# A change to a kernel

A Trainium2 kernel in raw Bass. Each change is traced through the code before it is run; then its result is given, and at the end why.

## The inputs

From the reference program:

~~~python
D_MODEL = 1024
BATCH = 1
SEQ = 256
DEPTH = 2
N_MIXERS = 2
N_A_LAYERS = (DEPTH + 1) // 2
N_B_LAYERS = DEPTH // 2
EPS = 1e-6
D_FF = ((8 * D_MODEL // 3 + 127) // 128) * 128
A_DK = 128
A_DV = 128
A_HEADS = D_MODEL // A_DK
A_CONV = 4
A_CHUNK = 64
B_HD = 64
B_HEADS = D_MODEL // B_HD
B_KV_HEADS = 4
B_WINDOW = 128
B_BLOCK = 128
DEPTH_2 = 1
HEAD_DIM = 64
ATTN_Q_HEADS = D_MODEL // (2 * HEAD_DIM)
ATTN_KV_HEADS = ATTN_Q_HEADS // 4
ATTN_GROUP = ATTN_Q_HEADS // ATTN_KV_HEADS
ATTN_WIDTH = ATTN_Q_HEADS * HEAD_DIM
KV_WIDTH = ATTN_KV_HEADS * HEAD_DIM
WINDOW = 128
BLOCK = 128
ROPE_THETA = 500000.0
ROT_DIM = HEAD_DIM // 4
RWKV_HEADS = D_MODEL // (2 * HEAD_DIM)
RWKV_WIDTH = RWKV_HEADS * HEAD_DIM
DECAY_RANK = 64
ICLR_RANK = 64
GATE_RANK = 128
N_BRANCH = 2
D_FF_2 = 4 * D_MODEL
PLE_DIM = 256
NORM_EPS = 1e-6
GN_EPS = 64e-5
O_Q = 0
O_K = O_Q + ATTN_WIDTH
O_V = O_K + KV_WIDTH
O_RWKV = O_V + KV_WIDTH
O_GATE = O_RWKV + RWKV_COLS
_drawn_inputs = setup_inputs
def setup_inputs(seed=0):
    out = dict(first_inputs(seed))
    for name, value in second_inputs(seed + 1).items():
        if name != "x":
            out[name + "_2"] = value
    return out
def setup_inputs(seed=0):
    import zlib
    import numpy as np
    out = dict(_drawn_inputs(seed))
    spreads = {}
    factors = {'ffn1_norm': 3.741,
     'ffn2_norm': 4.946,
     'a_out_norm': 4.998,
     'b_sinks': 8.577,
     'q_norm_2': 8.0,
     'k_norm_2': 8.0,
     'sink_2': 8.0,
     'w2_2': 4.435,
     'k_k_2': 4.038,
     'k_a_2': 3.266,
     'lnx_w_2': 3.857,
     'lnx_b_2': 8.0,
     'norm_ple_2': 26.328,
     'b_b_in': 6.519,
     'b_b_out': 6.877}
    for name, (base, spread) in spreads.items():
        noise = np.random.default_rng([zlib.crc32(name.encode()), seed]).standard_normal(out[name].shape)
        drawn = base * np.exp(spread * noise) if base else spread * noise
        out[name] = __import__('jax').numpy.asarray(drawn.astype(out[name].dtype))
    for name, factor in factors.items():
        out[name] = (out[name] * factor).astype(out[name].dtype)
    return out
~~~

## The kernel

This version passes the check below. Parts that the changes do not touch are left out, as marked.

~~~python
import numpy as np
import concourse.bass as bass
from concourse import mybir
F32 = mybir.dt.float32
F32R = mybir.dt.float32r
U32 = mybir.dt.uint32
ALU = mybir.AluOpType
ACT = mybir.ActivationFunctionType
AX = mybir.AxisListType
P = 128
T = 256
NB = T // P
D = 1024
KD = D // P
# ... lines 15 to 21 left out
LN_EXP = "natural_log_exp_and_others"
# ... lines 23 to 28 left out
CONST_PARTS = [
# ... lines 30 to 33 left out
def _places(parts):
    where, cols = {}, 0
# ... lines 36 to 39 left out
CONST_AT, CONST_COLS = _places(CONST_PARTS)
MASK_AT, MASK_COLS = _places(MASK_PARTS)
def constants():
# ... lines 43 to 59 left out
        for half in (0, 8):
# ... lines 61 to 63 left out
    up, upi, lo, loi = p < f, p <= f, p > f, p >= f
# ... lines 65 to 83 left out
ROWS_A = {}
ROWS_B = {}
def _rows():
    at = 0
# ... lines 88 to 90 left out
        ROWS_A[name] = (at, n)
        at += n
    n_a = at
    at = 0
    for name, n in (("a_w_conv", 96), ("w0_2", 8), ("a0_2", 8), ("r_k_2", 8), ("a_out_norm", 1),
                    ("q_norm_2", 1), ("k_norm_2", 1), ("k_k_2", 4)):
        ROWS_B[name] = (at, n)
        at += n
    return n_a, at
N_ROWS_A, N_ROWS_B = _rows()
JOBS = [("gu0", "narrow", 11), ("down0", "wide", 11), ("a_in", "narrow", 8), ("a_out", "wide", 4),
# ... lines 102 to 112 left out
IN_DMAS = 34
class Map:
    def __init__(self, nc, at, end):
        self.nc, self.at, self.end = nc, at, end
    def take(self, name, shape, dt=F32):
        n = 1
        for x in shape[1:]:
            n *= x
        n *= 1 if dt == mybir.dt.uint8 else 4
        t = self.nc.alloc_sbuf_tensor_at(name, list(shape), dt, offset=self.at)
        self.at += -(-n // 32) * 32
        assert self.at <= self.end, (name, self.at, self.end)
        return t
# ... lines 126 to 132 left out
def repeat(eng, n, body, chain=None, links=0):
# ... lines 134 to 143 left out
    if chain:
        assert chain.n - start == links, (chain.n - start, links)
# ... lines 146 to 149 left out
def build(nc, A, out, stop=None):
# ... lines 151 to 155 left out
    xT = fixed.take("xT", [P, KD, T])
    cst = fixed.take("cst", [P, CONST_COLS])
    msk = fixed.take("msk", [P, MASK_COLS], mybir.dt.uint8)
    cols = fixed.take("cols", [P, 2 * P])
    bcast = fixed.take("bcast", [P, 40])
    p_hi = fixed.take("p_hi", [P, 2, T], F32R)
    p_lo = fixed.take("p_lo", [P, 2, T], F32R)
    ba_raw = fixed.take("ba_raw", [P, KD, 16])
    small = fixed.take("small", [P, 64])
    scratch_at = fixed.at
    sq = fixed.take("sq", [P, KD, T])
    rstd = fixed.take("rstd", [P, T])
    full3 = fixed.take("full3", [P, 3, 2, T])
    h_at = fixed.at
    h_hi = fixed.take("h_hi", [P, KD, T], F32R)
    h_lo = fixed.take("h_lo", [P, KD, T], F32R)
    arena = fixed.at
    end = 229344
    m = Map(nc, arena, end)
    g_hi = m.take("g_hi", [P, NF, T], F32R)
    g_lo = m.take("g_lo", [P, NF, T], F32R)
# ... lines 177 to 186 stand in the diff
        a, b = CONST_AT[name]
        return cst[:, a:b]
    def mask8(name):
        a, b = MASK_AT[name]
        return msk[:, a:b]
    def column(name, i=0):
        if name in ROWS_A:
            return cols[:, ROWS_A[name][0] + i:ROWS_A[name][0] + i + 1]
        return cols[:, P + ROWS_B[name][0] + i:P + ROWS_B[name][0] + i + 1]
    ident = constant("ident")
    ones = constant("ones")
    ones_head = constant("ones_head")
    eps_col = cst[:, CONST_AT["tiny"][0]:CONST_AT["tiny"][0] + 1]
    one_col = cst[:, CONST_AT["tiny"][0] + 3:CONST_AT["tiny"][0] + 4]
    D_ps = nc.alloc_psum_tensor("dense_ps", [P, 4, 512], F32)
    M_ps = nc.alloc_psum_tensor("mixer_ps", [P, 4, 512], F32)
# ... lines 203 to 207 left out
    def alone(eng):
        eng.nop().then_inc(sem("passed"), 1)
# ... lines 210 to 214 left out
    dense_drained = sem("dense_drained")
# ... lines 216 to 221 left out
    h_ready = sem("h_ready")
    h_rounded, cols_ready = sem("h_rounded"), sem("cols_ready")
    act_ready = sem("act_ready")
    g_ready = sem("g_ready")
    x_loaded, const_loaded, in_loaded = sem("x_loaded"), sem("const_loaded"), sem("in_loaded")
# ... lines 227 to 245 left out
    pieces_of = {n: 2 * c if k == "narrow" else c for n, k, c in JOBS}
# ... lines 247 to 253 left out
    BEFORE = {"mixer_a": "down0", "ffn1": "a_out", "ffn2": "down1", "mixer_b": "down2", "ffn3": "b_out",
# ... lines 255 to 263 left out
    x_ready = sem("x_ready")
# ... lines 265 to 271 left out
    def wait_half(eng, job, e):
        if e == 0:
            eng.wait_ge(half_filled, wide_jobs.index(job) + 1)
        else:
            eng.wait_ge(piece_used, PIECE_OF[job] + pieces_of[job])
# ... lines 277 to 292 left out
    m.at = per_group
    o_hi = m.take("o_hi", [P, 8, T], F32R)
    o_lo = m.take("o_lo", [P, 8, T], F32R)
    m.at = per_group
# ... lines 297 to 307 left out
    at = m.at
    inv = m.take("inv_a", [P, 8, P])
    m.at = at
    g_upto = m.take("g_upto", [P, 8, P])
    at = m.at
    inv_t = m.take("inv_t_a", [P, 8, P])
    m.at = at
    v_now = m.take("v_now", [P, HG, T])
    at = m.at
    ly = m.take("ly_a", [P, 8, P])
    m.at = at
    dec_strict = m.take("dec_strict", [P, 8, P])
    m.at = at
    rest = m.take("rest_a", [P, HG, P])
    m.at = at + 8 * P * 4
# ... lines 323 to 358 left out
    def inverse_pe(pe, nt_of, x, xt, y, ready, batch, last, beside=lambda lv: None):
        low, up = slice(64, P), slice(0, 64)
# ... lines 361 to 394 left out
    def inverse_act(act, y, batch, beside=lambda lv: None):
        beside(0)
        for lv in range(1, LEVELS):
            for half in range(2):
                act.wait_ge(y_mm, 14 * batch + 2 * lv + half + 1)
                act.activation(y[:, 4 * half:4 * half + 4, :], banks(half, 1), ACT.Copy).then_inc(y_kept, 1)
            beside(lv)
    def inverse_dve(dve, nt_of, x, xt, batch, last, beside=lambda lv: None):
# ... lines 403 to 429 left out
    def mixer_a_pe(pe, run_narrow, wide):
# ... lines 431 to 444 left out
        pe.wait_ge(dense_drained, 2 + FILL_OF["a_in"] + COUNT_OF["a_in"])
# ... lines 446 to 508 left out
    def mixer_a_act(act, link, narrow, splits):
# ... lines 510 to 534 left out
        act.activation(ba_fm[:, :], M_ps[0:16, 0, 0:T], ACT.Copy).then_inc(ba_kept, 1)
# ... lines 536 to 546 left out
        def group(g):
# ... lines 548 to 551 left out
            act.activation(v_now[:, :, :], qkv[:, bass.ds(4 * g + 16, 4), :], ACT.Copy).then_inc(a_vnow, 1)
# ... lines 553 to 557 left out
            act.activation(k_tok[:, :, :], banks(0, 2), ACT.Copy).then_inc(a_ktok, 1)
# ... lines 559 to 563 left out
            act.activation(state[:, :, :], banks(1, 1), ACT.Copy).then_inc(a_state, 1)
# ... lines 565 to 574 left out
    def mixer_a_pool(pool):
        def group(g):
# ... lines 577 to 579 left out
            pool.tensor_copy(inv_t[:, :, :], over_mid(ident, 8)).then_inc(a_init, 1)
# ... lines 581 to 589 left out
    def mixer_a_dve(dve, link, narrow, splits, split_act):
# ... lines 591 to 593 left out
        split_act(ba_raw[:, :, :], ba_hi[:, :, 0:16], ba_lo[:, :, 0:16]).then_inc(ba_ready, 1)
        def conv(c, q):
# ... lines 596 to 604 left out
            last.then_inc(dense_drained, 1)
            dve.wait_ge(dense_drained, 2 + f0 + c + 1)
            dve.nop().then_inc(a_conv, 1)
        narrow("a_in", conv, 2, 0, 6)
        def z(c, q):
            dve.wait_ge(a_z, c + 1)
            zc = z_gate[:, 4 * c:4 * c + 4, :]
            dve.tensor_scalar(zc, zc, column("a_out_norm"), None, ALU.mult).then_inc(dense_drained, 1)
# ... lines 613 to 629 left out
        dve.nop().then_inc(a_gate[5], 1)
        dve.nop().then_inc(a_free, 1)
# ... lines 632 to 681 left out
        for half in range(2):
            k4 = slice(4 * half, 4 * half + 4)
            split_act(qkv[:, 16 + 4 * half:20 + 4 * half, :], o_hi[:, k4, :], o_lo[:, k4, :]).then_inc(a_osplit, 2)
# ... lines 685 to 746 left out
    def att_act(act, groups, small_, buf, base):
# ... lines 748 to 756 left out
        for n, g in enumerate(groups):
# ... lines 758 to 761 left out
            act.activation(buf["p_t"][:, n % 2, :, keep, :],
                           D_ps[:, 0:2, :].rearrange("p b (t k q) -> p (b t) k q", t=2, k=NB)[:, :, keep, :],
                           ACT.Copy).then_inc(att_ptkept, 1)
    def att_dve(dve, link, groups, small_, buf, sink, o_hi_, o_lo_, split_act, base):
# ... lines 766 to 774 left out
        def kept(n):
# ... lines 776 to 779 left out
            split_act(o_, o_hi_[:, k2, t_], o_lo_[:, k2, t_]).then_inc(att_out, 1)
# ... lines 781 to 825 left out
    def mixer_b_dve(dve, link, narrow, splits, split_act, before_norm, by_rms):
        f0 = FILL_OF["b_in"]
        def body(c, q):
            ps = D_ps[:, 2 * ((f0 + q) % 2):2 * ((f0 + q) % 2) + 2, :].rearrange("p a (k t) -> p (a k) t", t=T)
            dve.tensor_tensor(qkv_b[:, 4 * c:4 * c + 4, :], ps, by_rms(4), ALU.mult).then_inc(dense_drained, 1)
            dve.wait_ge(dense_drained, 2 + f0 + c + 1)
# ... lines 832 to 842 left out
        for e in range(2):
# ... lines 844 to 848 left out
            last.then_inc(dense_drained, 1)
# ... lines 850 to 859 left out
    at = m.at
# ... lines 861 to 863 left out
    m.at = at
    buf_c = att_buffers(m, "c")
    m.at = at2
    small_r = m.take("small_r", [P, 64])
    at = m.at
# ... lines 869 to 878 left out
    m.at = at
# ... lines 880 to 948 left out
    def load_lora(act):
        act.wait_ge(x_ready, 2)
        act.dma_start(lora[0:64, :, :], A["w2_2"][0].rearrange("d r c -> r d c")).then_inc(lora_loaded, 16)
        act.dma_start(lora[64:128, :, :], A["a2_2"][0].rearrange("d r c -> r d c")).then_inc(lora_loaded, 16)
        act.dma_start(g2w[:, :], A["g2_2"][0]).then_inc(lora_loaded, 16)
    def hybrid_pe(pe, run_narrow, wide):
        run_narrow("in2")
        pe.wait_ge(dense_drained, 2 + FILL_OF["in2"] + COUNT_OF["in2"])
# ... lines 957 to 1139 left out
    def hybrid_pool(pool):
        pool.wait_ge(x_ready, 2)
# ... lines 1142 to 1144 left out
        pool.wait_ge(dense_drained, 2 + FILL_OF["in2"] + 5)
# ... lines 1146 to 1151 left out
        pool.tensor_copy(xt_raw[:, :, :], over_mid(ident, 8)).then_inc(r_init, 1)
        pool.wait_ge(r_free, 1)
        pool.tensor_copy(x_r[:, :, :], over_mid(ident, 8))
        pool.tensor_copy(xt_r[:, :, :], over_mid(ident, 8)).then_inc(r_init, 1)
    def hybrid_act(act, link, narrow, splits):
# ... lines 1157 to 1161 left out
        def gates_(c, q):
            act.wait_ge(dense_drained, 2 + f0 + 5 + c + 1)
# ... lines 1164 to 1191 left out
        act.activation(gg[:, :, :], M_ps[:, 0:2, :].rearrange("p b (k t) -> p (b k) t", t=T), ACT.Copy).then_inc(c_g, 1)
# ... lines 1193 to 1203 left out
        def key_root(i):
            act.wait_ge(r_ssm, i + 1)
            link(act.activation(kk_rs[:, :], kk_rs[:, :], ACT.Ln, scale=2.0 ** 24))
            act.activation(kk_rs[:, :], kk_rs[:, :], ACT.Exp, scale=-0.5,
                           bias=cst[:, CONST_AT["tiny"][0] + 2:CONST_AT["tiny"][0] + 3]).then_inc(r_rk, 1)
# ... lines 1209 to 1215 left out
        def turned(i):
            act.wait_ge(r_vturn, i + 1)
            act.activation(v_tok_r[:, :, :], D_ps[:, 2, 0:T].rearrange("p (b i) -> p b i", i=P),
                           ACT.Copy).then_inc(r_vtok, 1)
            act.wait_ge(r_bkt, i + 1)
            act.activation(bk_tok[:, :, :, :], D_ps[:, 3, :].rearrange("p (d x i) -> p d x i", d=2, x=2),
                           ACT.Copy).then_inc(r_bktok, 1)
# ... lines 1223 to 1251 left out
        def apply(i):
            for phase in range(2):
                act.wait_ge(r_w, 2 * i + phase + 1)
                act.activation(w_sys[:, :, :], banks(0, 1), ACT.Copy).then_inc(r_wk, 1)
            if i and i + 1 < RT:
                act.activation(XT_R[(i + 1) % 2][:, :, :], over_mid(ident, 8), ACT.Copy).then_inc(r_init, 1)
            act.wait_ge(r_y, i + 1)
            act.activation(y_n(i), D_ps[:, 1, 0:T], ACT.Copy).then_inc(r_yk, 1)
# ... lines 1260 to 1269 left out
    def hybrid_dve(dve, link, narrow, splits, split_act, by_rms):
        f0 = FILL_OF["in2"]
        def keep(c, q):
            ps = D_ps[:, 2 * ((f0 + q) % 2):2 * ((f0 + q) % 2) + 2, :].rearrange("p a (k t) -> p (a k) t", t=T)
            if c == 0:
                dve.tensor_tensor(qk[:, 0:4, :], ps, by_rms(4), ALU.mult).then_inc(dense_drained, 1)
            elif c == 1:
                dve.tensor_tensor(qk[:, 4, :], ps[:, 0, :], rstd[:, :], ALU.mult)
                dve.tensor_tensor(v_c[:, 0, :], ps[:, 1, :], rstd[:, :], ALU.mult)
                dve.tensor_tensor(zp[:, 0:2, 1:T + 1], ps[:, 2:4, :], by_rms(2), ALU.mult).then_inc(dense_drained, 1)
            else:
                dve.tensor_tensor(zp[:, 4 * c - 6:4 * c - 2, 1:T + 1], ps, by_rms(4),
                                  ALU.mult).then_inc(dense_drained, 1)
# ... lines 1283 to 1285 left out
        def gates_(c):
            ps = D_ps[:, 2 * ((f0 + 5 + c) % 2):2 * ((f0 + 5 + c) % 2) + 2, :].rearrange("p a (k t) -> p (a k) t", t=T)
            dve.tensor_tensor(gts[:, 4 * c:4 * c + 4, :], ps, by_rms(4), ALU.mult).then_inc(dense_drained, 1)
# ... lines 1289 to 1326 left out
        dve.tensor_scalar(small_r[:, 40:44], cols[:, k_a:k_a + 4], -1.0, 1.0, ALU.mult, ALU.add).then_inc(r_free, 1)
# ... lines 1328 to 1480 left out
        for k in range(2):
            k2 = slice(2 * k, 2 * k + 2)
            split_act(zs[:, k2, :], rw_hi[:, k2, :], rw_lo[:, k2, :]).then_inc(r_split, 1)
        dve.wait_ge(r_split, 2)
        splits(2)
        for job, which in (("up_attn", 0), ("up_rwkv", 1)):
            f0 = FILL_OF[job]
            dst = merged if which == 0 else branch
            for e in range(2):
                wait_half(dve, job, e)
                ps = D_ps[:, 2 * ((f0 + e) % 2):2 * ((f0 + e) % 2) + 2, :].rearrange("p a (k t) -> p (a k) t", t=T)
                k4 = slice(4 * e, 4 * e + 4)
                dve.tensor_tensor(dst[:, k4, :], ps, gts[:, 8 * which + 4 * e:8 * which + 4 * e + 4, :],
                                  ALU.mult).then_inc(dense_drained, 1)
            splits(2 if which == 0 else 0)
        dve.wait_ge(dense_drained, 2 + FILL_OF["up_rwkv"] + 2)
        for k in range(4):
            k2 = slice(2 * k, 2 * k + 2)
            link(dve.tensor_tensor(merged[:, k2, :], merged[:, k2, :], branch[:, k2, :], ALU.add))
            split_act(merged[:, k2, :], mg_hi[:, k2, :], mg_lo[:, k2, :]).then_inc(m_ready, 1)
# ... lines 1501 to 1508 left out
    def ple_dve(dve, link, splits, norm):
        f0 = FILL_OF["ple"]
        for e in range(2):
            wait_half(dve, "ple", e)
            ps = D_ps[:, 2 * ((f0 + e) % 2):2 * ((f0 + e) % 2) + 2, :].rearrange("p a (k t) -> p (a k) t", t=T)
            dve.tensor_copy(ple_out[:, 4 * e:4 * e + 4, :], ps).then_inc(dense_drained, 1)
        norm("ple")
        splits(4)
        for e in range(2):
# ... lines 1518 to 1520 left out
            dve.tensor_tensor(xT[:, k4, :], xT[:, k4, :], ple_gate[:, k4, :], ALU.add).then_inc(x_final, 1)
    with nc.Block() as block:
        @block.sync
        def _(sp):
            def load_piece(p, src0, src1, turn=0):
                slot = p % RAW_SLOTS
                if p >= RAW_SLOTS:
                    sp.wait_ge(lo_ready, p - RAW_SLOTS + 1 + RAW_SLOTS * turn)
# ... lines 1529 to 1538 left out
                sp.dma_start(d0, src0).then_inc(raw_loaded[slot], 16)
                sp.dma_start(d1, src1).then_inc(raw_loaded[slot], 16)
            def load_gated(job):
                name, layer = gated[job]
                w = A[name][layer].rearrange("(k p) (s n) -> p k s n", p=P, s=2)
                p0 = PIECE_OF[job]
                def chunk(c, j, turn):
                    for r in range(2):
                        cols_ = w[:, 4 * r:4 * r + 4, :, bass.ds(c * 2 * P, 2 * P)]
                        load_piece(p0 + 2 * j + r, cols_[:, :, 0, :], cols_[:, :, 1, :], turn)
# ... lines 1549 to 1555 stand in the diff
                def turn(t):
                    chunk(2 * t + 2 * first, 2 * first, t)
                    chunk(2 * t + 2 * first + 1, 2 * first + 1, t)
                repeat(sp, whole, turn)
                for c in range(2 * (whole + first), n):
                    chunk(c, c, 0)
            def load_narrow(job):
                w = A[others[job]][0].rearrange("(k p) n -> p k n", p=P)
                p0, n = PIECE_OF[job], COUNT_OF[job]
# ... lines 1565 to 1571 left out
                repeat(sp, n // 2, turn)
                for c in range(n // 2 * 2, n):
                    chunk(c, c, 0)
            def load_wide(job):
                name, layer = downs.get(job) or (others[job], 0)
                w = A[name][layer].rearrange("(k p) n -> k p n", p=P)
                p0, n = PIECE_OF[job], COUNT_OF[job]
                def turn(t):
                    for r in range(4):
                        k = 2 * r + 8 * t
                        load_piece(p0 + r, w[bass.ds(k, 1)].rearrange("a p n -> (a p) n"),
                                   w[bass.ds(k + 1, 1)].rearrange("a p n -> (a p) n"), t)
# ... lines 1584 to 1596 stand in the diff
                        for c in range(2):
                            for s in range(2):
                                sp.dma_start(rows[at + 4 * c:at + 4 * c + 4, which, 64 * s:64 * s + 64],
                                             v[c, s]).then_inc(in_loaded, 16)
                                count += 1
                        sp.dma_start(rows[at + 8:at + 12, which, :],
                                     A[name][0, 1024:1536].rearrange("(r e) -> r e", e=P)).then_inc(in_loaded, 16)
                        count += 1
                        continue
                    if name in ("q_norm_2", "k_norm_2"):
                        for s in range(2):
                            sp.dma_start(rows[at:at + 1, which, 64 * s:64 * s + 64], A[name]).then_inc(in_loaded, 16)
                            count += 1
                        continue
                    ap = A[name]
# ... lines 1612 to 1634 stand in the diff
                        sp.wait_ge(r_y, RT - 1)
                    {"gu": load_gated}.get(j[:2], load_wide if kind_of[j] == "wide" else load_narrow)(j)
            sp.wait_ge(out_kept, NB)
            for b in range(NB):
                sp.dma_start(out[0, b * P:(b + 1) * P, :], y_tok[:, b, :]).then_inc(out_stored, 16)
            sp.wait_ge(out_stored, 16 * NB)
        @block.tensor
        def _(pe):
# ... lines 1643 to 1646 left out
            def narrow(job):
                p0, f0 = PIECE_OF[job], FILL_OF[job]
                h0 = h_before(stage_of[job])
                def chunk(j, turn, first=False):
                    pair = (f0 + j) % 2
                    pe.wait_ge(dense_drained, f0 + j + 1 + 2 * turn)
                    for r in range(2):
                        p = p0 + 2 * j + r
                        pe.wait_ge(lo_ready, p + 1 + 4 * turn)
                        for k in range(4):
                            kt = 4 * r + k
                            if first and kt == KD - 1 and stage_of[job] in LATE_SCALE:
                                norm(stage_of[job])
                            if first and kt % 2 == 0:
                                pe.wait_ge(h_ready, h0 + kt // 2 + 1)
                            for nt in range(4):
                                def part(w):
                                    return w[:, p % 2, 512 * k + P * nt:512 * k + P * nt + P]
                                o = D_ps[:, 2 * pair + nt // 2, T * (nt % 2):T * (nt % 2) + T]
                                last = three(o, part(w_hi), part(w_lo), h_hi[:, kt, :], h_lo[:, kt, :],
                                             start=kt == 0 and nt % 2 == 0, stop=kt == KD - 1 and nt % 2 == 1)
                        if r == 0:
# ... lines 1669 to 1679 stand in the diff
                    chunk(done + 1, t)
                repeat(pe, (n - done) // 2, turn)
                for c in range(done + (n - done) // 2 * 2, n):
                    chunk(c, 0)
            def wide(job, mh, ml, ready=None, beside=lambda r: None):
                p0, f0, n = PIECE_OF[job], FILL_OF[job], COUNT_OF[job]
                pe.wait_ge(dense_drained, f0 + 2)
                for r in range(n):
# ... lines 1688 to 1701 left out
                                     mh[:, kt, :], ml[:, kt, :],
                                     start=kt == 0 and nt % 2 == 0, stop=kt == 2 * n - 1 and nt % 2 == 1)
                        if final and k == 1 and nt == 3:
                            last.then_inc(half_filled, 1)
# ... lines 1706 to 1734 stand in the diff
                elif s == "mixer_b":
                    mixer_b_pe(pe, run_narrow, wide)
                elif s == "hybrid":
                    hybrid_pe(pe, run_narrow, wide)
                elif s == "ple":
                    wide("ple", p_hi, p_lo)
                    norm(s)
                    wide("ple_gate", h_hi, h_lo, (h_ready, h_before("ple")))
            pe.wait_ge(x_final, 2)
            for b in range(NB):
                for k in range(KD):
                    last = pe.transpose(M_ps[:, (k // 4) + 2 * b, P * (k % 4):P * (k % 4) + P],
                                        xT[:, k, P * b:P * b + P], ident)
                last.then_inc(out_turned, 1)
        @block.gpsimd
        def _(pool):
            pool.wait_ge(const_loaded, 16)
            for s in STAGES[1:-1]:
                n = NORM[s]
                for half in range(2):
                    pool.wait_ge(sq_ready, 2 * n + half + 1)
                    k = 4 * half
                    pool.tensor_tensor(sq[:, k:k + 2, :], sq[:, k:k + 2, :], sq[:, k + 2:k + 4, :],
                                       ALU.add).then_inc(sq_folded, 1)
# ... lines 1759 to 1763 left out
                pool.nop().then_inc(sq_folded, 1)
                if s == "ffn0":
                    pool.wait_ge(mask_loaded, 16)
                    pool.tensor_copy(msk[:, :], mask_f32[:, :]).then_inc(mask_kept, 1)
                elif s == "mixer_a":
# ... lines 1769 to 1772 left out
        def _(act):
            link = Chain(act, sem("act_chain"))
            ahead = [0]
            def split_hi(turn=0, q=0):
# ... lines 1777 to 1782 left out
                if p in HEAD_PIECES:
                    assert isinstance(turn, int)
                    for k in range(4):
                        last = act.activation(as_heads(w_hi, p % 2, k), by_heads(raw, p % RAW_SLOTS, k), ACT.Copy)
                    last.then_inc(hi_ready, 1)
                    return
                act.activation(w_hi[:, p % 2, :], raw[:, p % RAW_SLOTS, :], ACT.Copy).then_inc(hi_ready, 1)
            def splits(n):
                n = min(n, n_pieces - ahead[0])
                def turn(t):
                    for q in range(4):
                        split_hi(t, q)
                repeat(act, n // 4, turn)
                ahead[0] += n // 4 * 4
                for _ in range(n % 4):
                    split_hi()
                    ahead[0] += 1
            def narrow(job, body, links=0, first=0, n=None, close=True):
                n, p0 = n or COUNT_OF[job], PIECE_OF[job] + 2 * first
                if stage_of[job] in LATE_SCALE:
# ... lines 1803 to 1832 left out
                    body(n - 1, (n - 1) % 2)
                    split_hi(0, 1)
                    ahead[0] += 2
            def norm(stage):
# ... lines 1837 to 1844 stand in the diff
                for half in range(2):
                    if fill is None:
                        act.wait_ge(x_ready, x_ready_at(stage))
                    else:
# ... lines 1849 to 1872 stand in the diff
                    up, down = jobs_of[s]
                    f0 = FILL_OF[up]
                    def body(c, q):
                        act.wait_ge(gate_scaled, chunk_of[up] + c + 1)
                        act.activation(act2[:, q, :, :], act2[:, q, :, :], ACT.Silu).then_inc(act_ready, 1)
                    def body_relu(c, q):
                        act.wait_ge(dense_drained, 2 + f0 + c)
# ... lines 1880 to 1884 left out
                    if up == "ff1":
                        narrow(up, body_relu, 0, 0, 6, False)
                        for c in (6, 7):
                            narrow(up, lambda _c, _q: body_relu(c, c % 2), 0, c, 1, c == 7)
                    else:
                        narrow(up, body)
                    splits(pieces_of[down] - 1)
                elif s == "mixer_a":
                    mixer_a_act(act, link, narrow, splits)
                elif s == "mixer_b":
                    mixer_b_act(act, link, narrow, splits)
                elif s == "hybrid":
                    hybrid_act(act, link, narrow, splits)
                elif s == "ple":
                    ple_act(act, link, splits)
            for b in range(NB):
                act.wait_ge(out_turned, b + 1)
                act.activation(y_tok[:, b, :], M_ps[:, 2 * b:2 * b + 2, :].rearrange("p a n -> p (a n)"),
                               ACT.Copy).then_inc(out_kept, 1)
        @block.vector
        def _(dve):
# ... lines 1906 to 1920 left out
            def splits(n):
                n = min(n, n_pieces - ahead[0])
                def turn(t):
                    for q in range(4):
                        split_lo(t, q)
                repeat(dve, n // 4, turn)
                ahead[0] += n // 4 * 4
                for _ in range(n % 4):
                    split_lo()
                    ahead[0] += 1
# ... lines 1931 to 1966 left out
            def split_act(full, hi, lo):
                link(dve.tensor_copy(hi, full))
                return dve.tensor_tensor(lo, full, hi.bitcast(F32), ALU.subtract)
            def times_w(stage, halves=(0, 1)):
                name, c0 = NORM_COL[stage]
                turn_ = [st for st in STAGES if st in LATE_SCALE].index(stage)
                for j in [2 * e + i for e in halves for i in range(2)]:
# ... lines 1974 to 1977 left out
                    last.then_inc(h_ready, 1)
            def norm(stage, to_h=True):
# ... lines 1980 to 1986 left out
                if not to_h:
                    for k in range(KD):
                        last = dve.scalar_tensor_tensor(out=xT[:, k, :], in0=xT[:, k, :], scalar=column(name, c0 + k),
                                                        in1=rstd[:, :], op0=ALU.mult, op1=ALU.mult)
                    last.then_inc(x_ready, 1)
                    dve.wait_ge(x_ready, x_ready_at("hybrid"))
                    return
                for j in range(6):
                    last = None
                    if j >= 2:
                        i = j - 2
                        dve.tensor_tensor(h_lo[:, 2 * i:2 * i + 2, :], full3[:, i % 3, :, :],
                                          h_hi[:, 2 * i:2 * i + 2, :].bitcast(F32),
                                          ALU.subtract).then_inc(h_ready, 1)
                    if j < 4:
                        for k in (2 * j, 2 * j + 1):
                            last = dve.scalar_tensor_tensor(out=full3[:, j % 3, k % 2, :], in0=xT[:, k, :],
                                                            scalar=column(name, c0 + k), in1=rstd[:, :],
                                                            op0=ALU.mult, op1=ALU.mult)
                    if 1 <= j < 5:
                        i = j - 1
                        last = dve.tensor_copy(h_hi[:, 2 * i:2 * i + 2, :], full3[:, i % 3, :, :])
                    if last is not None:
                        link(last)
            def before_norm(stage, e):
                dve.wait_ge(dense_drained, 2 + fill_before(stage) + e + 1)
                times_w(stage, (e,))
            def next_stage(s):
                return STAGES[STAGES.index(s) + 1]
            def residual(job, scale):
                f0 = FILL_OF[job]
                for e in range(2):
                    pair = 2 * ((f0 + e) % 2)
                    wait_half(dve, job, e)
                    x2 = xT[:, 4 * e:4 * e + 4, :].rearrange("p k t -> p (k t)")
                    dve.scalar_tensor_tensor(out=x2, in0=D_ps[:, pair:pair + 2, :].rearrange("p a n -> p (a n)"),
                                             scalar=scale, in1=x2, op0=ALU.mult, op1=ALU.add).then_inc(dense_drained, 1)
                    if e:
                        splits(1)
                    if next_stage(stage_of[job]) in LATE_SCALE:
                        before_norm(next_stage(stage_of[job]), e)
# ... lines 2028 to 2048 stand in the diff
                if s != "ple":
                    norm(s, s != "final_norm")
                if s == "mixer_a":
                    dve.wait_ge(mask_kept, 1)
                if s in ("ffn0", "ffn1", "ffn2", "ffn3", "ffn4"):
                    up, down = jobs_of[s]
                    f0, c0 = FILL_OF[up], chunk_of[up]
                    def body(c, q):
# ... lines 2057 to 2059 left out
                        dve.tensor_tensor(full2[:, q, :, :], upper, by_rms(2), ALU.mult).then_inc(dense_drained, 1)
                        dve.wait_ge(dense_drained, 2 + f0 + c + 1)
                        dve.wait_ge(act_ready, chunk_of[up] + c + 1)
                        link(dve.tensor_tensor(full2[:, q, :, :], act2[:, q, :, :], full2[:, q, :, :], ALU.mult))
                        k = bass.ds(2 * c, 2)
                        split_act(full2[:, q, :, :], g_hi[:, k, :], g_lo[:, k, :]).then_inc(g_ready, 1)
                    def body_square(c, q):
                        for b in range(2):
                            dve.wait_ge(act_ready, chunk_of[up] + 2 * c + b + 1)
                            link(dve.tensor_tensor(full2[:, b, :, :], act2[:, b, :, :], by_rms(2), ALU.mult))
                            ins = dve.tensor_tensor(full2[:, b, :, :], full2[:, b, :, :], full2[:, b, :, :], ALU.mult)
                            if b:
                                ins.then_inc(dense_drained, 1)
                                dve.wait_ge(dense_drained, 2 + f0 + c + 1)
                            else:
                                link(ins)
                            k = bass.ds(4 * c + 2 * b, 2)
                            split_act(full2[:, b, :, :], g_hi[:, k, :], g_lo[:, k, :]).then_inc(g_ready, 1)
                    if up == "ff1":
                        narrow(up, body_square, 5, 0, 6, False)
                        for c in (6, 7):
# ... lines 2081 to 2087 stand in the diff
                    residual("a_out", 1.0)
                elif s == "mixer_b":
                    mixer_b_dve(dve, link, narrow, splits, split_act, before_norm, by_rms)
                elif s == "hybrid":
                    hybrid_dve(dve, link, narrow, splits, split_act, by_rms)
                    residual("out2", 1.0)
                elif s == "ple":
                    ple_dve(dve, link, splits, norm)
            if STAGES[-2] != "ple":
                dve.wait_ge(dense_drained, 2 + FILL_OF[jobs[-1]] + 2)
                dve.nop().then_inc(x_final, 2)
_INS = ["x", "ffn1_norm", "ffn1_w_gu", "ffn1_w_down", "mix_norm", "ffn2_norm", "ffn2_w_gu", "ffn2_w_down",
        "a_w_in", "a_w_conv", "a_A_log", "a_dt_bias", "a_out_norm", "a_w_out", "b_w_in", "b_b_in", "b_sinks",
        "b_w_out", "b_b_out", "final_norm", "p_2", "norm_mix_2", "w_in_2", "shift_mu_2", "q_norm_2", "k_norm_2",
        "sink_2", "w0_2", "w2_2", "a0_2", "a2_2", "g2_2", "k_k_2", "k_a_2", "r_k_2", "lnx_w_2", "lnx_b_2",
        "w_up_attn_2", "w_up_rwkv_2", "w_out_2", "norm_ffn_2", "w_ff1_2", "w_ff2_2", "norm_ple_2",
        "w_ple_gate_2", "w_ple_2"]
def kernel(**inputs):
# ... lines 2106 to 2110 left out
    A = {k[3:]: nc.dram_tensor(k, a.shape, mybir.dt.from_np(a.dtype), kind="ExternalInput").ap()
         for k, a in arrays.items()}
    out = nc.dram_tensor("out_0", (1, T, D), F32, kind="ExternalOutput").ap()
    build(nc, A, out)
    r = run_bass_kernel_spmd(nc, [arrays], core_ids=[0])
    return r.results[0]["out_0"]
~~~

## The check

Each version is built for the chip and then run in the instruction-level simulator with its race detector on. The run must end, and the outputs must be finite and agree with the reference within bounds. A version can fail by a data race, a semaphore race, a deadlock, NaN or inf, wrong values, a read of memory that it has not written, or a refusal by the build. The simulator fills memory that was never written with NaN and refuses most reads of bytes that still belong to an earlier tile.

## Change 1, to the kernel above

~~~diff
--- before.py
+++ after.py
@@ -177,10 +177,10 @@
     act2 = m.take("act2", [P, 2, 2, T])
     full2 = m.take("full2", [P, 2, 2, T])
     mask_f32 = m.take("mask_f32", [P, MASK_COLS])
+    rows = m.take("rows", [P, 2, P])
+    p_tok = m.take("p_tok", [P, NB, 2 * P])
     m = Map(nc, arena, end)
-    rows = m.take("rows", [P, 2, P])
     x_tok = m.take("x_tok", [P, NB, D])
-    p_tok = m.take("p_tok", [P, NB, 2 * P])
     m = Map(nc, arena, end)
     y_tok = m.take("y_tok", [P, NB, D])
     def constant(name):
@@ -1549,7 +1549,9 @@
                 first = 1 if p0 == 0 else 0
                 if first:
                     chunk(0, 0, 0)
+                    sp.dma_start(cst[:, P:CONST_COLS], A["consts"][:, P:CONST_COLS]).then_inc(const_loaded, 16)
                     chunk(1, 1, 0)
+                    load_rest()
                     sp.dma_start(mask_f32[:, :], A["masks"]).then_inc(mask_loaded, 16)
                 n = COUNT_OF[job]
                 whole = n // 2 - first
@@ -1584,13 +1586,13 @@
                 repeat(sp, n // 4, turn)
                 for r in range(n // 4 * 4, n):
                     load_piece(p0 + r, w[2 * r], w[2 * r + 1])
-            def load_rows():
+            def load_rows(names_, loaded=in_loaded):
                 def rows_of(name):
                     if name in ROWS_A:
                         return 0, *ROWS_A[name]
                     return 1, *ROWS_B[name]
                 count = 0
-                for name in list(ROWS_A) + list(ROWS_B):
+                for name in names_:
                     which, at, n = rows_of(name)
                     if name == "b_b_in":
                         v = A[name][0, 0:1024].rearrange("(c s t d) -> c s t d", c=2, s=2, t=4)
@@ -1612,23 +1614,25 @@
                     names = "abcd"[:len(ap.shape)]
                     flat = ap if len(ap.shape) == 1 else ap.rearrange(
                         " ".join(names) + " -> (" + " ".join(names) + ")")
-                    sp.dma_start(rows[at:at + n, which, :], flat.rearrange("(r e) -> r e", e=P)).then_inc(in_loaded, 16)
+                    sp.dma_start(rows[at:at + n, which, :], flat.rearrange("(r e) -> r e", e=P)).then_inc(loaded, 16)
                     count += 1
                 return count
+            def load_rest():
+                for b in range(NB):
+                    sp.dma_start(p_tok[:, b, :], A["p_2"][0, 0, b * P:(b + 1) * P, :]).then_inc(in_loaded, 16)
+                n_rows = load_rows((list(ROWS_A) + list(ROWS_B))[1:])
+                assert n_rows == IN_DMAS - 8, n_rows
+                at = 0
+                for name, n in (("a_A_log", 8), ("a_dt_bias", 8), ("b_sinks", 16), ("sink_2", 8)):
+                    sp.dma_start(bcast[:, at:at + n], A[name].to_broadcast((P, n))).then_inc(in_loaded, 16)
+                    at += n
+                with nc.allow_non_contiguous_dma(reason="the last 16 columns of w_in"):
+                    sp.dma_start(ba_raw[:, :, :],
+                                 A["a_w_in"][0, :, 4096:4112].rearrange("(k p) n -> p k n", p=P)).then_inc(in_loaded, 16)
+            sp.dma_start(cst[:, 0:P], A["consts"][:, 0:P]).then_inc(x_loaded, 16)
+            load_rows(list(ROWS_A)[:1], x_loaded)
             for b in range(NB):
                 sp.dma_start(x_tok[:, b, :], A["x"][0, b * P:(b + 1) * P, :]).then_inc(x_loaded, 16)
-            sp.dma_start(cst[:, :], A["consts"]).then_inc(const_loaded, 16)
-            for b in range(NB):
-                sp.dma_start(p_tok[:, b, :], A["p_2"][0, 0, b * P:(b + 1) * P, :]).then_inc(in_loaded, 16)
-            n_rows = load_rows()
-            assert n_rows == IN_DMAS - 7, n_rows
-            at = 0
-            for name, n in (("a_A_log", 8), ("a_dt_bias", 8), ("b_sinks", 16), ("sink_2", 8)):
-                sp.dma_start(bcast[:, at:at + n], A[name].to_broadcast((P, n))).then_inc(in_loaded, 16)
-                at += n
-            with nc.allow_non_contiguous_dma(reason="the last 16 columns of w_in"):
-                sp.dma_start(ba_raw[:, :, :],
-                             A["a_w_in"][0, :, 4096:4112].rearrange("(k p) n -> p k n", p=P)).then_inc(in_loaded, 16)
             for s in STAGES:
                 for j in jobs_of.get(s, []):
                     if j == "up_rwkv":
@@ -1669,11 +1673,12 @@
                             last.then_inc(piece_used, 1)
                     last.then_inc(piece_used, 1)
                 return chunk
-            def run_narrow(job):
+            def run_narrow(job, after_two=lambda: None):
                 n = COUNT_OF[job]
                 chunk = narrow(job)
                 for c in range(2):
                     chunk(c, 0, first=c == 0)
+                after_two()
                 done = 2
                 def turn(t):
                     chunk(done, t)
@@ -1706,29 +1711,34 @@
                     last.then_inc(piece_used, 1)
                     beside(r)
             def norm(stage):
+                if stage == "ffn0":
+                    pe.wait_ge(const_loaded, 16)
                 pe.wait_ge(sq_summed, NORM[stage] + 1)
                 pe.matmul(M_ps[:, 0, 0:T], ones, sq[:, 0, :], start=True, stop=True).then_inc(ss_ready, 1)
-            pe.wait_ge(const_loaded, 16)
-            pe.wait_ge(x_loaded, 16 * NB)
-            for b in range(NB):
-                for k in range(KD):
-                    bank = M_ps if k < 4 else D_ps
-                    last = pe.transpose(bank[:, k % 4, P * b:P * b + P], x_tok[:, b, P * k:P * k + P], ident)
-            last.then_inc(start_turned, 1)
-            pe.wait_ge(in_loaded, 16 * IN_DMAS)
-            pe.wait_ge(x_ready, 1)
-            for b in range(NB):
-                for k in range(2):
-                    pe.transpose(M_ps[:, 1, T * k + P * b:T * k + P * b + P], p_tok[:, b, P * k:P * k + P], ident)
-            for i, n in enumerate((N_ROWS_A, N_ROWS_B)):
-                last = pe.transpose(M_ps[:, 2 + i, T:T + n], rows[0:n, i, :], ident[0:n, 0:n])
-            last.then_inc(start_turned, 1)
+            pe.wait_ge(x_loaded, 16 * (NB + 2))
+            n0 = ROWS_A["ffn1_norm"][1]
+            pe.transpose(M_ps[:, 2, T:T + n0], rows[0:n0, 0, :], ident[0:n0, 0:n0])
+            for k in (0, 4):
+                for b in range(NB):
+                    for i in range(4):
+                        last = pe.transpose((M_ps if k == 0 else D_ps)[:, i, P * b:P * b + P],
+                                            x_tok[:, b, P * (k + i):P * (k + i) + P], ident)
+                last.then_inc(start_turned, 1)
+            def rest_turned():
+                pe.wait_ge(in_loaded, 16 * IN_DMAS - 16)
+                pe.wait_ge(x_ready, 1)
+                for b in range(NB):
+                    for k in range(2):
+                        pe.transpose(M_ps[:, 1, T * k + P * b:T * k + P * b + P], p_tok[:, b, P * k:P * k + P], ident)
+                for i, n in enumerate((N_ROWS_A, N_ROWS_B)):
+                    last = pe.transpose(M_ps[:, 2 + i, T:T + n], rows[0:n, i, :], ident[0:n, 0:n])
+                last.then_inc(start_turned, 1)
             for s in STAGES[1:-1]:
                 if s not in LATE_SCALE and s != "ple":
                     norm(s)
                 if s in ("ffn0", "ffn1", "ffn2", "ffn3", "ffn4"):
                     up, down = jobs_of[s]
-                    run_narrow(up)
+                    run_narrow(up, after_two=rest_turned if s == "ffn0" else lambda: None)
                     wide(down, g_hi, g_lo, (g_ready, chunk_of[up]))
                 elif s == "mixer_a":
                     mixer_a_pe(pe, run_narrow, wide)
@@ -1837,8 +1847,8 @@
                 n = NORM[stage]
                 fill = fill_before(stage)
                 late = stage in LATE_SCALE
-                if stage == "ffn0":
-                    act.wait_ge(cols_ready, 1)
+                if stage in ("ffn0", "mixer_a"):
+                    act.wait_ge(cols_ready, 1 + (stage == "mixer_a"))
                 def square(half):
                     act.activation(sq[:, 4 * half:4 * half + 4, :], xT[:, 4 * half:4 * half + 4, :],
                                    ACT.Square).then_inc(sq_ready, 1)
@@ -1849,24 +1859,30 @@
                         act.wait_ge(dense_drained, 2 + fill + half + 1)
                     if late:
                         name, c0 = NORM_COL[stage]
+                        if stage == "ffn0" and half:
+                            act.wait_ge(dense_drained, 2)
                         for k in range(4 * half, 4 * half + 4):
                             ins = act.activation(h_hi[:, k, :], xT[:, k, :], ACT.Copy, scale=column(name, c0 + k))
                             if k % 2:
                                 ins.then_inc(h_rounded, 1)
                     else:
                         square(half)
-                    if half == 0 and stage in BEFORE:
+                    if half == 0 and stage in BEFORE or stage == "ffn0" and half == 0:
                         splits(1)
                 if late:
                     square(0)
                     square(1)
                     splits(1)
                 act.preload_act_table_set(LN_EXP)
+                if stage == "ffn0":
+                    act.wait_ge(const_loaded, 16)
                 act.wait_ge(ss_ready, n + 1)
                 link(act.activation(rstd[:, :], M_ps[:, 0, 0:T], ACT.Ln, bias=eps_col, scale=1.0 / D))
                 act.activation(rstd[:, :], rstd[:, :], ACT.Exp, scale=-0.5).then_inc(rstd_ready, 1)
-            act.wait_ge(const_loaded, 16)
-            splits(2)
+            act.preload_act_table_set(LN_EXP)
+            splits(1)
+            act.wait_ge(start_turned, 2)
+            act.activation(xT[:, 4:8, :], D_ps[:, :, 0:T], ACT.Copy).then_inc(dense_drained, 2)
             for s in STAGES[1:-1]:
                 norm(s)
                 if s in ("ffn0", "ffn1", "ffn2", "ffn3", "ffn4"):
@@ -2028,21 +2044,22 @@
             def by_rms(n):
                 return over_mid(rstd[:, :], n)
             dve.wait_ge(start_turned, 1)
-            dve.tensor_copy(xT[:, 0:4, :], M_ps[:, :, 0:T])
-            dve.tensor_copy(xT[:, 4:8, :], D_ps[:, :, 0:T]).then_inc(x_ready, 1)
+            n0 = ROWS_A["ffn1_norm"][1]
+            dve.tensor_copy(cols[:, 0:n0], M_ps[:, 2, T:T + n0]).then_inc(cols_ready, 1)
+            dve.tensor_copy(xT[:, 0:4, :], M_ps[:, :, 0:T]).then_inc(x_ready, 1)
             dve.wait_ge(x_ready, 1)
-            dve.nop().then_inc(dense_drained, 2)
-            dve.wait_ge(start_turned, 2)
-            dve.tensor_copy(cols[:, 0:N_ROWS_A], M_ps[:, 2, T:T + N_ROWS_A])
-            dve.tensor_copy(cols[:, P:P + N_ROWS_B], M_ps[:, 3, T:T + N_ROWS_B]).then_inc(cols_ready, 1)
             dve.wait_ge(cols_ready, 1)
+            splits(1)
             times_w("ffn0", (0,))
             splits(1)
             times_w("ffn0", (1,))
-            splits(1)
-            dve.wait_ge(h_ready, 4)
-            link(dve.tensor_copy(full3[:, 0, :, :], M_ps[:, 1, :].rearrange("p (k t) -> p k t", t=T)))
-            link(split_act(full3[:, 0, :, :], p_hi[:, :, :], p_lo[:, :, :]))
+            def rest_kept():
+                dve.wait_ge(start_turned, 3)
+                dve.tensor_copy(cols[:, n0:N_ROWS_A], M_ps[:, 2, T + n0:T + N_ROWS_A])
+                dve.tensor_copy(cols[:, P:P + N_ROWS_B], M_ps[:, 3, T:T + N_ROWS_B]).then_inc(cols_ready, 1)
+                link(dve.tensor_copy(full3[:, 0, :, :], M_ps[:, 1, :].rearrange("p (k t) -> p k t", t=T)))
+                link(split_act(full3[:, 0, :, :], p_hi[:, :, :], p_lo[:, :, :]))
+                dve.wait_ge(cols_ready, 2)
             for s in STAGES[1:-1]:
                 if s == "hybrid":
                     times_w(s)
@@ -2081,7 +2098,12 @@
                             narrow(up, lambda _c, _q: body_square(c, c % 2), 0, c, 1, c == 7)
                     else:
                         narrow(up, body, 2)
-                    splits(pieces_of[down] - 1)
+                    if s == "ffn0":
+                        splits(4)
+                        rest_kept()
+                        splits(pieces_of[down] - 5)
+                    else:
+                        splits(pieces_of[down] - 1)
                     residual(down, 1.0 if up == "ff1" else 0.5)
                 elif s == "mixer_a":
                     mixer_a_dve(dve, link, narrow, splits, split_act)
~~~

### Trace

**1. Hunks in order.**
- Map: `rows` and `p_tok` move behind `mask_f32`; `x_tok` starts at `arena`.
- `load_gated`: the `cst[:, P:]` DMA comes after chunk 0, and `load_rest()` after chunk 1.
- `load_rows`: takes names and a semaphore.
- SP head: `cst[:, 0:P]` and the first row go on `x_loaded`; the rest becomes `load_rest`.
- `run_narrow`: gains `after_two`.
- PE: `norm` waits `const_loaded`; the start transposes are split; `rest_turned` is new.
- ACT `norm`: `cols_ready` waits, a `dense_drained` wait, an early split, a const wait.
- ACT head: it drains `D_ps` into `xT[:, 4:8]`.
- DVE head: early `cols`, half of `xT`, `rest_kept`.
- DVE ffn0: `splits(4)`, `rest_kept()`, `splits(pieces_of[down] - 5)`.

**2. Map.** `p_tok` and `rows` are now filled while ffn0 runs, so aliasing `g_hi` would have been fatal. They now sit past `full2` and `mask_f32`, clear of every ffn buffer in that map. Growth is 1024 + 2048 = 3072 bytes. The total cannot be formed, because the leading fixed takes and `MASK_COLS` are left out. `x_tok` (8192 B) still aliases `g_hi`. The first `g_hi` write follows a PE fill, which PE issues after the `x_tok` transposes; the Trainium skill has matmuls start and complete in program order, so those reads are done.

**3. Load counts.** `x_loaded`: `cst` 1, first row 1, x 2, giving 64 = `16 * (NB + 2)`. `in_loaded`: 2 for `p_tok`, then `n_rows` (was 27, now 26 = 34 - 8), 4 for `bcast`, 1 for `ba_raw`, giving 33 × 16 = 528 = `16 * IN_DMAS - 16`. Both waits ask the full sum, so no partial completion can meet them. `const_loaded` keeps a single DMA of 16. The special names in `load_rows` still count on `in_loaded`; the one early row uses `loaded`, provided the first name is `ffn1_norm`. Its definition is left out, as is the position of `ident` in `CONST_PARTS`; the slices `rows[0:n0]` and `cst[:, 0:P]` assume both come first.

**4. Can SP or PE block?** SP issues pieces 0, 1, the constants, pieces 2, 3, the rest, then masks. `load_piece` waits only from `RAW_SLOTS` up, on `lo_ready`, which DVE raises from raw and `hi_ready` for the first pieces, behind its own wait for `start_turned` 1. `load_rest` is defined before the stage loop calls `load_gated`, so the name resolves. PE's `rest_turned` comes after chunks 0 and 1, which need pieces 0 to 3 and `const_loaded`, all issued before or beside it. Nothing SP must do before `load_rest` depends on `start_turned` 3.

**5. Start transposes.** PE writes `M_ps[:, 2, T:T+n0]`, then `M_ps` banks 0 to 3 columns 0..255 (`start_turned` 1), then `D_ps` (`start_turned` 2). Does DVE read a bank that PE is writing? DVE waits 1 and reads only `M_ps`; PE is then in `D_ps`. ACT waits `start_turned` 2 before `D_ps`. Different banks on all sides, so the collision rule of the Trainium skill's PSUM page is kept. ACT reading PSUM and writing fp32 SBUF is legal.

**6. Who guards xT 4:8?** `x_ready` 1 now covers only half 0. ACT's reader of half 1 first executes `act.wait_ge(dense_drained, 2)`, met by its own `.then_inc(dense_drained, 2)`. On DVE, `times_w("ffn0", (1,))` reads the same half. Its waits are left out (lines 1974 to 1977). It must take `h_hi`, which ACT publishes through `h_rounded` after that wait; with such a wait the order holds. The squares follow on ACT itself.

**7. `dense_drained` as a count.** PE chunk 0 waits 1, chunk 1 waits 2; ACT's single +2 meets both once `D_ps` is read. Can DVE's drain of fill 0 count first? It needs fill 0, which needs `h_ready` up to 4, hence ACT past its wait. The increments are therefore ordered.

**8. Splits.** ACT earlier: 2, then 1 in the late branch = 3. Now 1, 1 at half 0, 1 = 3. DVE earlier: two; now two, one before `times_w` half 0. DVE piece 0 needs `hi_ready` 1, which ACT gives before waiting on anything from DVE. Then ACT waits `start_turned` 2 and `cols_ready` 1; DVE gives `cols_ready` before its split. Half 0: `h_rounded`, then piece 1; DVE `times_w` half 0, then piece 1. ACT's third split comes after the squares, so the `sq_summed` that PE needs at kt 7 is not held behind it. No cycle.

At the end of ffn0, down0 is wide with 11 pieces: 4 + 6 = 10, as `11 - 1`.

**9. `rest_turned` against M_ps.** It writes banks 1, 2 and 3. The earlier DVE reads ended by `x_ready` 1, which it waits for; the `cols` copy is moreover covered by `cols_ready` 1 before `times_w`, then `h_ready` to PE. ACT's `Ln` reads bank 0 only, and may run beside it. `rest_kept` waits `start_turned` 3 and reads banks 1 to 3 while PE works in `D_ps` for down0. The next PE use of `M_ps` banks 1 to 3 is in mixer_a, behind a_in: a_in starts at fill 13 and its first chunk waits `dense_drained` 14, i.e. 12 fills drained, the twelfth being `residual` half 0, which DVE issues after `rest_kept`. Bank reuse is ordered.

**10. The removed `h_ready` 4 wait.** It stood before the write of `full3[:, 0]`. `rest_kept` writes it after DVE has waited through the ffn0 chunks, whose fills required PE to see `h_ready` 4. The old readers are finished. The link chain covers copy to split.

**11. Readers of `cols`, `bcast`, `ba_raw`.** The early part holds `n0` columns, and ffn0 needs only `ffn1_norm`. `rest_kept` writes from `n0` on, disjoint from ACT's ffn0 scales. DVE ends with `dve.wait_ge(cols_ready, 2)`; ACT's mixer_a norm waits `1 + True` = 2, before any square. Pool's mixer_a work starts from `sq_ready`, raised after that. So mixer_a buffers that overlay `rows` or `p_tok` are written after PE read them, and `bcast` and `ba_raw` have landed, since `start_turned` 3 follows `in_loaded` 528.

**12. Readers of the late constants.** PE reads `ones` after its new wait in `norm`; ACT reads `eps_col` after `act.wait_ge(const_loaded, 16)`; Pool keeps its wait. ACT's earlier Copy and Square calls name no `cst` column.

**13. Weighing.** No printed line yields a fault. The riskiest new access is DVE's read of `xT[:, 4:8]` now written by ACT, closed by ACT's `dense_drained` 2 wait ahead of `h_rounded`, if `times_w` waits on the latter. Residual doubt lies in the unseen total of space, the unseen order of constants and rows, and any unseen wait for the old `in_loaded` total. The forecast is that the version passes.

Verdict before the run: it passes the check (chance of passing: 82 in 100).

### Result

The version passed the check. It also gave the right result on a Trainium2 chip.

## Why change 1 passed

A near version failed with a semaphore race:

~~~text
SemaphoreRace: SP (I-171) increments semaphore 121:const_loaded from 16 to 32 and is not ordered after PE (I-1263)'s wait for it >= 16, which can be met by SP (I-163) (incremented it to 16) and also by this update: on hardware the wait may pass after either.
~~~

From that version to this one (the hunks that bear on the fault; 3 others are left out):

~~~diff
--- before.py
+++ after.py
@@ -1630,6 +1630,6 @@
                     sp.dma_start(ba_raw[:, :, :],
                                  A["a_w_in"][0, :, 4096:4112].rearrange("(k p) n -> p k n", p=P)).then_inc(in_loaded, 16)
-            sp.dma_start(cst[:, 0:P], A["consts"][:, 0:P]).then_inc(const_loaded, 16)
-            load_rows(list(ROWS_A)[:1])
+            sp.dma_start(cst[:, 0:P], A["consts"][:, 0:P]).then_inc(x_loaded, 16)
+            load_rows(list(ROWS_A)[:1], x_loaded)
             for b in range(NB):
                 sp.dma_start(x_tok[:, b, :], A["x"][0, b * P:(b + 1) * P, :]).then_inc(x_loaded, 16)
@@ -1713,12 +1713,10 @@
             def norm(stage):
                 if stage == "ffn0":
-                    pe.wait_ge(const_loaded, 32)
+                    pe.wait_ge(const_loaded, 16)
                 pe.wait_ge(sq_summed, NORM[stage] + 1)
                 pe.matmul(M_ps[:, 0, 0:T], ones, sq[:, 0, :], start=True, stop=True).then_inc(ss_ready, 1)
-            pe.wait_ge(const_loaded, 16)
-            pe.wait_ge(in_loaded, 16)
+            pe.wait_ge(x_loaded, 16 * (NB + 2))
             n0 = ROWS_A["ffn1_norm"][1]
             pe.transpose(M_ps[:, 2, T:T + n0], rows[0:n0, 0, :], ident[0:n0, 0:n0])
-            pe.wait_ge(x_loaded, 16 * NB)
             for k in (0, 4):
                 for b in range(NB):
@@ -1761,5 +1759,5 @@
         @block.gpsimd
         def _(pool):
-            pool.wait_ge(const_loaded, 32)
+            pool.wait_ge(const_loaded, 16)
             for s in STAGES[1:-1]:
                 n = NORM[s]
@@ -1878,5 +1876,5 @@
                 act.preload_act_table_set(LN_EXP)
                 if stage == "ffn0":
-                    act.wait_ge(const_loaded, 32)
+                    act.wait_ge(const_loaded, 16)
                 act.wait_ge(ss_ready, n + 1)
                 link(act.activation(rstd[:, :], M_ps[:, 0, 0:T], ACT.Ln, bias=eps_col, scale=1.0 / D))
~~~

The easiest place to break is the counting of the early loads. PE now needs `ident`, in `cst[:, 0:P]`, before the remaining constants have landed, so a partial wait on a shared semaphore is tempting.

This version puts the early pair on `x_loaded`: the `cst[:, 0:P]` DMA, one DMA of the first name's rows through `load_rows(list(ROWS_A)[:1], x_loaded)`, and two `x_tok` DMAs. That makes 64, and PE waits `16 * (NB + 2)`, the full sum. `const_loaded` gets one DMA, and every printed waiter asks 16. `in_loaded` gets 2 + 26 + 4 + 1 = 33 DMAs, 528, and `16 * IN_DMAS - 16` is 528.

The near version put both `cst` DMAs on `const_loaded` and had `pe.wait_ge(const_loaded, 16)` with the total at 32. The message names I-163, I-171 and PE's I-1263; likely these are the two `cst` DMAs and that wait. Its `pe.wait_ge(in_loaded, 16)` has the same form, though the message does not name it.

The rule is stated by the message. The Trainium skill's DMA page agrees: when two DMAs in flight share a semaphore, early engine increments of the second can fill the count of the first. What the near version does on a chip was not run.

The trace in hindsight. The forecast was right. Step 3 decided it: it summed `x_loaded` to 64 and `in_loaded` to 528, found one DMA on `const_loaded`, and noted that "no partial completion can meet them"; a wait that part of the total can meet, while an increment ordered neither after the wait nor after the increments it counted can still come, is exactly the near version's fault.

Step 13 ranked the `xT[:, 4:8]` handover as riskiest rather than the load semaphores; the printed waits close the load semaphores and ACT's side of the handover, while DVE's side rests on the waits of `times_w`, which are not printed.

Steps 3, 6 and 9 rest partly on left-out lines: the order of `CONST_PARTS` and the rows, the waits inside `times_w`, and `FILL_OF`. Step 2 could not form the space total. The pass, in the simulator and on a chip, settles the doubts about space, ordering of constants and rows, and any unseen wait on the old `in_loaded` total.

To carry over. When a change splits one load into an early and a late DMA, sum every increment on each semaphore and check that no wait asks for less than the total while another unordered DMA can still raise it.
